# Layer-norm tail of the MLP stage's last block: residual rows held in the idle weight buffers, four statistics slots, and normalisation shared between the Vector, Scalar and Pool engines

A Trainium2 kernel in raw Bass, reviewed for correctness before it was run.

## The reference

~~~python
import math
import jax
import jax.numpy as jnp
from jax import lax
import numpy as np
D_MODEL = 1024
BATCH = 1
SEQ = 2048
DEPTH = 1
DEC_BATCH = 1
DEC_SEQ = 32
PAST_LEN = 512
CHUNK = 64
N_META = 16
META_PAD = CHUNK - N_META
DN_HEADS = 8
DN_DK = 64
DN_DV = 64
DN_QK = DN_HEADS * DN_DK
DN_V = DN_HEADS * DN_DV
CONV_W = 4
CONV_CH = 2 * DN_QK + DN_V
SWA_HEADS = 8
SWA_KV = 2
SWA_G = SWA_HEADS // SWA_KV
SWA_HD = 64
WINDOW = 128
WIN_CHUNKS = WINDOW // CHUNK
N_BUCKETS = 32
MAX_DIST = 128
D_FF = 4 * D_MODEL
MIX_WIDTH = DN_V + SWA_HEADS * SWA_HD
OFF_Z = CONV_CH
OFF_A = OFF_Z + DN_V
OFF_B = OFF_A + DN_HEADS
OFF_SQ = OFF_B + DN_HEADS
OFF_SK = OFF_SQ + SWA_HEADS * SWA_HD
OFF_SV = OFF_SK + SWA_KV * SWA_HD
PROJ_WIDTH = OFF_SV + SWA_KV * SWA_HD
DEEP_ALPHA = (2 * DEPTH) ** 0.25
DEEP_BETA = (8 * DEPTH) ** -0.25
LN_EPS = 1e-5
NORM_EPS = 1e-6
kernel_name = 'hybrid_deltanet_swa_streaming_step'
def layer_norm(x, g, b):
    xf = x.astype(jnp.float32)
    mu = jnp.mean(xf, -1, keepdims=True)
    var = jnp.mean(jnp.square(xf - mu), -1, keepdims=True)
    return ((xf - mu) * lax.rsqrt(var + LN_EPS) * g.astype(jnp.float32) + b.astype(jnp.float32)).astype(x.dtype)
def l2_normalize(x):
    return x * lax.rsqrt(jnp.sum(jnp.square(x), -1, keepdims=True) + NORM_EPS)
def t5_bucket(rel):
    half = N_BUCKETS // 2
    max_exact = half // 2
    n = jnp.abs(rel)
    large = max_exact + (jnp.log(jnp.maximum(n, 1).astype(jnp.float32) / max_exact)
                         / math.log(MAX_DIST / max_exact) * (half - max_exact)).astype(jnp.int32)
    large = jnp.minimum(large, half - 1)
    return jnp.where(rel > 0, half, 0) + jnp.where(n < max_exact, n, large)
def rel_bias(table, n_q, n_k, key_offset):
    rel = (jnp.arange(n_k)[None, :] - key_offset) - jnp.arange(n_q)[:, None]
    b = table.astype(jnp.float32)[t5_bucket(rel)]
    return b.reshape(n_q, n_k, SWA_KV, SWA_G).transpose(2, 3, 0, 1)
def short_conv(x, buf, w):
    L = x.shape[1]
    xp = jnp.concatenate([buf.astype(x.dtype), x], axis=1)
    y = sum(xp[:, j:j + L] * w[j] for j in range(CONV_W))
    return jax.nn.silu(y), xp[:, -(CONV_W - 1):]
def gated_delta_rule(q, k, v, g, beta, S0, chunk):
    B, L, H, DK = q.shape
    DV = v.shape[-1]
    n = L // chunk
    def blk(t):
        return jnp.moveaxis(t.reshape((B, n, chunk, H) + t.shape[3:]), 3, 1)
    q, k, v, g, beta = blk(q), blk(k), blk(v), blk(g), blk(beta)
    G = jnp.cumsum(g, axis=-1)
    idx = jnp.arange(chunk)
    causal = idx[:, None] >= idx[None, :]
    strict = idx[:, None] > idx[None, :]
    decay = jnp.exp(jnp.where(causal, G[..., :, None] - G[..., None, :], -jnp.inf))
    kk = jnp.einsum('bhnid,bhnjd->bhnij', k, k)
    A = jnp.where(strict, beta[..., :, None] * kk * decay, 0.0)
    T = A + jnp.eye(chunk, dtype=A.dtype)
    W = lax.linalg.triangular_solve(T, (beta * jnp.exp(G))[..., None] * k,
                                    left_side=True, lower=True, unit_diagonal=True)
    U = lax.linalg.triangular_solve(T, beta[..., None] * v,
                                    left_side=True, lower=True, unit_diagonal=True)
    qk = jnp.einsum('bhnid,bhnjd->bhnij', q, k) * decay
    q_dec = q * jnp.exp(G)[..., None]
    k_dec = k * jnp.exp(G[..., -1:] - G)[..., None]
    g_tot = jnp.exp(G[..., -1])
    def step(S, xs):
        W_c, U_c, qk_c, qd_c, kd_c, gt_c = xs
        u = U_c - jnp.einsum('bhck,bhkv->bhcv', W_c, S)
        o = jnp.einsum('bhck,bhkv->bhcv', qd_c, S) + jnp.einsum('bhij,bhjv->bhiv', qk_c, u)
        S = gt_c[..., None, None] * S + jnp.einsum('bhck,bhcv->bhkv', kd_c, u)
        return S, o
    xs = tuple(jnp.moveaxis(t, 2, 0) for t in (W, U, qk, q_dec, k_dec, g_tot))
    S, o = lax.scan(step, S0, xs)
    o = jnp.moveaxis(jnp.moveaxis(o, 0, 2), 1, 3).reshape(B, L, H, DV)
    return o, S
def deltanet_mixer(proj, conv_buf, S0, w_conv, a_log, dt_bias, norm_w, front_pad, chunk):
    B, L, _ = proj.shape
    f32 = jnp.float32
    qkv, conv_state = short_conv(proj[..., :CONV_CH], conv_buf, w_conv)
    qkv = qkv.astype(f32)
    q = l2_normalize(qkv[..., :DN_QK].reshape(B, L, DN_HEADS, DN_DK)) * DN_DK ** -0.5
    k = l2_normalize(qkv[..., DN_QK:2 * DN_QK].reshape(B, L, DN_HEADS, DN_DK))
    v = qkv[..., 2 * DN_QK:].reshape(B, L, DN_HEADS, DN_DV)
    a = proj[..., OFF_A:OFF_B].astype(f32)
    b = proj[..., OFF_B:OFF_SQ].astype(f32)
    g = -jnp.exp(a_log.astype(f32)) * jax.nn.softplus(a + dt_bias.astype(f32))
    beta = jax.nn.sigmoid(b)
    def pad(t):
        return jnp.pad(t, ((0, 0), (front_pad, 0)) + ((0, 0),) * (t.ndim - 2))
    o, S = gated_delta_rule(pad(q), pad(k), pad(v), pad(g), pad(beta), S0.astype(f32), chunk)
    o = o[:, front_pad:]
    z = proj[..., OFF_Z:OFF_A].astype(f32).reshape(B, L, DN_HEADS, DN_DV)
    o = o * lax.rsqrt(jnp.mean(jnp.square(o), -1, keepdims=True) + NORM_EPS) \
        * norm_w.astype(f32) * jax.nn.silu(z)
    return o.reshape(B, L, DN_V).astype(proj.dtype), conv_state, S.astype(S0.dtype)
def sink_attention(q, k, v, bias, key_valid, sinks):
    s = jnp.einsum('bnqhgd,bnshd->bnhgqs', q, k).astype(jnp.float32) * SWA_HD ** -0.5 + bias
    s = jnp.where(key_valid[None, :, None, None, None, :], s, -jnp.inf)
    sink = jnp.broadcast_to(sinks.astype(jnp.float32).reshape(SWA_KV, SWA_G)[None, None, :, :, None, None],
                            s.shape[:-1] + (1,))
    p = jax.nn.softmax(jnp.concatenate([s, sink], axis=-1), axis=-1)[..., :-1]
    return jnp.einsum('bnhgqs,bnshd->bnqhgd', p.astype(v.dtype), v)
def swa_prompt(proj, bias, key_valid, sinks):
    B, Lr, _ = proj.shape
    L = Lr + META_PAD
    n = L // CHUNK
    span = WIN_CHUNKS * CHUNK
    q = jnp.pad(proj[..., OFF_SQ:OFF_SK], ((0, 0), (META_PAD, 0), (0, 0)))
    q = q.reshape(B, n, CHUNK, SWA_KV, SWA_G, SWA_HD)
    k = proj[..., OFF_SK:OFF_SV].reshape(B, Lr, SWA_KV, SWA_HD)
    v = proj[..., OFF_SV:PROJ_WIDTH].reshape(B, Lr, SWA_KV, SWA_HD)
    pads = ((0, 0), (META_PAD + span, 0), (0, 0), (0, 0))
    kp, vp = jnp.pad(k, pads), jnp.pad(v, pads)
    kb = jnp.concatenate([kp[:, j * CHUNK:j * CHUNK + L].reshape(B, n, CHUNK, SWA_KV, SWA_HD)
                          for j in range(WIN_CHUNKS + 1)], axis=2)
    vb = jnp.concatenate([vp[:, j * CHUNK:j * CHUNK + L].reshape(B, n, CHUNK, SWA_KV, SWA_HD)
                          for j in range(WIN_CHUNKS + 1)], axis=2)
    o = sink_attention(q, kb, vb, bias, key_valid, sinks).reshape(B, L, SWA_HEADS * SWA_HD)
    return o[:, META_PAD:], k[:, -WINDOW:], v[:, -WINDOW:]
def swa_sample(proj, cache_k, cache_v, bias, sinks):
    B, D, _ = proj.shape
    q = proj[..., OFF_SQ:OFF_SK].reshape(B, 1, D, SWA_KV, SWA_G, SWA_HD)
    k = proj[..., OFF_SK:OFF_SV].reshape(B, D, SWA_KV, SWA_HD)
    v = proj[..., OFF_SV:PROJ_WIDTH].reshape(B, D, SWA_KV, SWA_HD)
    kb = jnp.concatenate([cache_k.astype(k.dtype), k], axis=1)[:, None]
    vb = jnp.concatenate([cache_v.astype(v.dtype), v], axis=1)[:, None]
    valid = jnp.ones((1, kb.shape[2]), bool)
    o = sink_attention(q, kb, vb, bias, valid, sinks)
    return o.reshape(B, D, SWA_HEADS * SWA_HD), k, v
def post_sublayers(h, mix, w_o, ln1_g, ln1_b, w_ff1, w_ff2, ln2_g, ln2_b):
    h = layer_norm(DEEP_ALPHA * h + mix @ w_o, ln1_g, ln1_b)
    f = jnp.square(jax.nn.relu(h @ w_ff1)) @ w_ff2
    return layer_norm(DEEP_ALPHA * h + f, ln2_g, ln2_b)
def setup_inputs(seed: int = 0) -> dict:
    key = jax.random.key(seed)
    ks = jax.random.split(key, 24)
    f32 = jnp.float32
    def nrm(k, shape, s):
        return jax.random.normal(k, shape, f32) * s
    cache_len = min(WINDOW, PAST_LEN)
    dt = jnp.exp(jax.random.uniform(ks[10], (DEPTH, DN_HEADS), f32, math.log(1e-3), math.log(1e-1)))
    return {
        'x_prompt': nrm(ks[0], (BATCH, SEQ, D_MODEL), 1.0),
        'x_sample': nrm(ks[1], (DEC_BATCH, DEC_SEQ, D_MODEL), 1.0),
        'state_delta': nrm(ks[2], (DEPTH, DEC_BATCH, DN_HEADS, DN_DK, DN_DV), 0.125),
        'state_conv': nrm(ks[3], (DEPTH, DEC_BATCH, CONV_W - 1, CONV_CH), 1.0),
        'cache_swa_k': nrm(ks[4], (DEPTH, DEC_BATCH, cache_len, SWA_KV, SWA_HD), 1.0),
        'cache_swa_v': nrm(ks[5], (DEPTH, DEC_BATCH, cache_len, SWA_KV, SWA_HD), 1.0),
        'meta_tokens': nrm(ks[6], (N_META, D_MODEL), 1.0),
        'ln_in_g': 1.0 + nrm(ks[7], (D_MODEL,), 0.02),
        'ln_in_b': nrm(ks[8], (D_MODEL,), 0.02),
        'w_in': nrm(ks[9], (DEPTH, D_MODEL, PROJ_WIDTH), D_MODEL ** -0.5),
        'w_conv': nrm(ks[11], (DEPTH, CONV_W, CONV_CH), CONV_W ** -0.5),
        'dn_a_log': jnp.log(jax.random.uniform(ks[12], (DEPTH, DN_HEADS), f32, 1.0, 16.0)),
        'dn_dt_bias': dt + jnp.log(-jnp.expm1(-dt)),
        'dn_norm': 1.0 + nrm(ks[13], (DEPTH, DN_DV), 0.02),
        'swa_sinks': nrm(ks[14], (DEPTH, SWA_HEADS), 0.5),
        'rel_bias_table': nrm(ks[15], (N_BUCKETS, SWA_HEADS), 0.5),
        'w_o': nrm(ks[16], (DEPTH, MIX_WIDTH, D_MODEL), MIX_WIDTH ** -0.5 * DEEP_BETA),
        'ln1_g': 1.0 + nrm(ks[17], (DEPTH, D_MODEL), 0.02),
        'ln1_b': nrm(ks[18], (DEPTH, D_MODEL), 0.02),
        'w_ff1': nrm(ks[19], (DEPTH, D_MODEL, D_FF), D_MODEL ** -0.5),
        'w_ff2': nrm(ks[20], (DEPTH, D_FF, D_MODEL), D_FF ** -0.5 * DEEP_BETA),
        'ln2_g': 1.0 + nrm(ks[21], (DEPTH, D_MODEL), 0.02),
        'ln2_b': nrm(ks[22], (DEPTH, D_MODEL), 0.02),
    }
def reference(x_prompt, x_sample, state_delta, state_conv, cache_swa_k, cache_swa_v,
              meta_tokens, ln_in_g, ln_in_b, w_in, w_conv, dn_a_log, dn_dt_bias, dn_norm,
              swa_sinks, rel_bias_table, w_o, ln1_g, ln1_b, w_ff1, w_ff2, ln2_g, ln2_b):
    B = x_prompt.shape[0]
    D = x_sample.shape[1]
    Wc = cache_swa_k.shape[2]
    span = WIN_CHUNKS * CHUNK
    meta = jnp.broadcast_to(meta_tokens.astype(x_prompt.dtype)[None], (B, N_META, D_MODEL))
    hp = layer_norm(jnp.concatenate([meta, x_prompt], axis=1), ln_in_g, ln_in_b)
    hs = layer_norm(x_sample, ln_in_g, ln_in_b)
    n_blk = (hp.shape[1] + META_PAD) // CHUNK
    key_idx = jnp.arange(n_blk)[:, None] * CHUNK + jnp.arange(span + CHUNK)[None, :] - span
    prompt_key_valid = key_idx >= META_PAD
    bias_prompt = rel_bias(rel_bias_table, CHUNK, span + CHUNK, span)
    bias_sample = rel_bias(rel_bias_table, D, Wc + D, Wc)
    zero_conv = jnp.zeros((B, CONV_W - 1, CONV_CH), state_conv.dtype)
    zero_S = jnp.zeros((B, DN_HEADS, DN_DK, DN_DV), state_delta.dtype)
    p_S, p_conv, p_k, p_v, s_S, s_conv, s_k, s_v = [], [], [], [], [], [], [], []
    for l in range(DEPTH):
        proj = hp @ w_in[l]
        dn_o, conv_new, S_new = deltanet_mixer(proj, zero_conv, zero_S, w_conv[l], dn_a_log[l],
                                               dn_dt_bias[l], dn_norm[l], META_PAD, CHUNK)
        sw_o, k_rows, v_rows = swa_prompt(proj, bias_prompt, prompt_key_valid, swa_sinks[l])
        hp = post_sublayers(hp, jnp.concatenate([dn_o, sw_o], axis=-1), w_o[l],
                            ln1_g[l], ln1_b[l], w_ff1[l], w_ff2[l], ln2_g[l], ln2_b[l])
        p_S.append(S_new); p_conv.append(conv_new); p_k.append(k_rows); p_v.append(v_rows)
        proj = hs @ w_in[l]
        dn_o, conv_new, S_new = deltanet_mixer(proj, state_conv[l], state_delta[l], w_conv[l], dn_a_log[l],
                                               dn_dt_bias[l], dn_norm[l], 0, D)
        sw_o, k_rows, v_rows = swa_sample(proj, cache_swa_k[l], cache_swa_v[l], bias_sample, swa_sinks[l])
        hs = post_sublayers(hs, jnp.concatenate([dn_o, sw_o], axis=-1), w_o[l],
                            ln1_g[l], ln1_b[l], w_ff1[l], w_ff2[l], ln2_g[l], ln2_b[l])
        s_S.append(S_new); s_conv.append(conv_new); s_k.append(k_rows); s_v.append(v_rows)
    y_prompt = hp[:, N_META:]
    y_sample = hs
    return (y_prompt, y_sample, jnp.stack(p_S), jnp.stack(p_conv), jnp.stack(p_k), jnp.stack(p_v),
            jnp.stack(s_S), jnp.stack(s_conv), jnp.stack(s_k), jnp.stack(s_v))
_drawn_inputs = setup_inputs
def setup_inputs(seed=0):
    import zlib
    import numpy as np
    out = dict(_drawn_inputs(seed))
    spreads = {}
    factors = {'meta_tokens': 4.355,
     'dn_norm': 23.134,
     'swa_sinks': 200.0,
     'rel_bias_table': 9.404,
     'ln1_g': 2.746,
     'ln1_b': 2.782,
     'ln2_g': 21.007,
     'ln2_b': 21.484,
     'cache_swa_k': 5.482,
     'cache_swa_v': 4.147}
    for name, (base, spread) in spreads.items():
        noise = np.random.default_rng([zlib.crc32(name.encode()), seed]).standard_normal(out[name].shape)
        drawn = base * np.exp(spread * noise) if base else spread * noise
        out[name] = jnp.asarray(drawn.astype(out[name].dtype))
    for name, factor in factors.items():
        out[name] = (out[name] * factor).astype(out[name].dtype)
    return out
~~~

## The kernel before

This version passed the check below.

Parts that the change does not touch are left out, as marked.

~~~python
from contextlib import ExitStack
import numpy as np
import concourse.bass as bass
import concourse.mybir as mybir
F32 = mybir.dt.float32
F32R = mybir.dt.float32r
ALU = mybir.AluOpType
ACT = mybir.ActivationFunctionType
AX = mybir.AxisListType
P = 128
D_MODEL = 1024
KT = D_MODEL // P
SEQ, N_META, DEC = 2048, 16, 32
TILES = 18
FRAME = TILES * P
FRONT = P - N_META
REAL = N_META + SEQ + DEC
SAMPLE0 = FRONT + N_META + SEQ
HEADS, HD = 8, 64
CONV_W = 4
CONV_UNITS, Z_UNIT, SQ_UNIT, SK_UNIT, SV_UNIT, AB_UNIT = 12, 12, 16, 20, 21, 22
UNITS = 23
FF = 4 * D_MODEL
FT = FF // P
WINDOW = 128
OUT_ROWS = SEQ + DEC
BLOCK = 416
BLOCKS = OUT_ROWS // BLOCK
LN_TILE = BLOCK // 4
N_BUCKETS, MAX_DIST = 32, 128
ALPHA = 2 ** 0.25
LN_EPS, NORM_EPS = 1e-5, 1e-6
MASKED = -1e30
LEVELS = (2, 4, 8, 16, 32)
CHUNK, SPAN = 64, 256
SKEW = 513
HIDING = (0, 1, TILES - 1)
REL = SPAN + P - 1
# ... lines 39 to 61 left out
class Memory:
    def __init__(self, nc, ctx, stage):
        self.nc, self.ctx, self.stage, self.sems = nc, ctx, stage, []
    def sb(self, name, shape, dt=F32):
        return self.ctx.enter_context(self.nc.sbuf_tensor(f"{self.stage}_{name}", shape, dt))
    def ps(self, name, shape=(P, 512)):
        return self.ctx.enter_context(self.nc.psum_tensor(f"{self.stage}_{name}", list(shape), F32))
    def sem(self, name):
        self.sems.append(self.ctx.enter_context(self.nc.semaphore(f"{self.stage}_{name}")))
# ... lines 71 to 83 left out
def project_stage(nc, io):
    with ExitStack() as ctx:
        m = Memory(nc, ctx, "a")
        NB = 420
        NBLK = [(n, min(NB, REAL - n)) for n in range(0, REAL, NB)]
        HIST = CONV_W - 1
        PRE = HIST + N_META + SEQ + HIST + DEC
        SRC_S = HIST + N_META + SEQ
# ... lines 92 to 110 left out
        HB = len(NBLK)
        CHUNK_COLS = 2 * P
        CHUNKS = REAL // CHUNK_COLS
        REST = REAL - CHUNKS * CHUNK_COLS
# ... lines 115 to 320 left out
        GATE_STEPS = 6
# ... lines 322 to 540 left out
def mix_stage(nc, io):
    with ExitStack() as ctx:
# ... lines 543 to 616 left out
        CONST_DMAS = 9
        LOADS = 7
        L = len(LEVELS)
        DELTA, ATTENTION = range(0, 4), range(4, 8)
# ... lines 621 to 952 left out
        def _(dve):
# ... lines 954 to 972 left out
            def front(t):
# ... lines 974 to 976 left out
                dve.wait_ge(s["gates_copied"], by(t, 1))
                dve.tensor_scalar(neg_beta[:, p, :], gate[:, HEADS:2 * HEADS], -1.0, None, ALU.mult).then_inc(s["beta_done"], 1)
                dve.wait_ge(s["cum_full"], by(t, 1))
                dve.tensor_copy(cum[:, 0, :], one2[:, 0:HEADS]).then_inc(s["cum_copied"], 1)
                dve.tensor_copy(cum_row[:, :], one2[0:HEADS, P:2 * P]).then_inc(s["cum_copied"], 1)
                dve.wait_ge(s["cum_copied"], by(t, 3, 2))
                dve.tensor_scalar(cum[:, 1, :], cum[:, 0, :], -1.0, None, ALU.mult).then_inc(s["cum_copied"], 1)
                for g in range(2):
                    hs = slice(4 * g, 4 * g + 4)
                    dve.wait_ge(s["gb_full"], by(t, 2, g + 1))
                    dve.tensor_tensor(decay[:, hs, :], heads4(inv[g]), per_head(future, 4), ALU.add).then_inc(s["em_done"], 1)
                    at_end = heads4(inv[g])[:, :, P - 1]
                    dve.tensor_tensor(ends[:, 0, hs], at_end, cum[:, 0, hs], ALU.subtract).then_inc(s["em_done"], 1)
                    dve.tensor_copy(ends[:, 1, hs], at_end).then_inc(s["em_done"], 1)
                for g in range(2):
                    dve.wait_ge(s["rnorm_done"], by(t, 2, g + 1))
                    dve.tensor_tensor(hat[:, p, 4 * g:4 * g + 4, :], qkv[:, 4 * g:4 * g + 4, :], at[:, 4 * g:4 * g + 4, :],
                                      ALU.mult).then_inc(s["hat_done"], 1)
                if t.reaches(2):
                    residual(t.plus(-2))
                for g in range(2):
# ... lines 998 to 1004 left out
                    dve.wait_ge(s["at_done"], by(t, 2, g + 1))
                    dve.tensor_tensor(work[:, hs, :], at[:, hs, :], per_head(first_off, 4), ALU.mult).then_inc(s["n_first"], 1)
                    dve.wait_ge(s["n_first"], by(t, 2, g + 1))
                    dve.tensor_tensor(nn[:, p, hs, :], per_head(ident, 4), work[:, hs, :], ALU.subtract).then_inc(s["n_init"], 1)
                dve.wait_ge(s["qk_full"], by(t, 1))
                dve.tensor_tensor(qk[:, p, :, :], heads4(wide2), decay[:, :, :], ALU.mult).then_inc(s["qk_scaled"], 1)
                dve.wait_ge(s["kv_turned"], by(t, 2, 1))
                dve.wait_ge(s["gate_exps"], by(t, 4))
                for g in range(2):
                    hs = slice(4 * g, 4 * g + 4)
                    dve.tensor_tensor(kd[:, p, hs, :], turned_heads(0, g), across(e_left[:, hs], HD), ALU.mult).then_inc(s["kd_done"], 1)
                if t.reaches(1):
                    dve.wait_ge(s["pt_full"], by(t.plus(-1), 2))
# ... lines 1018 to 1020 left out
                for j, ps in ((0, wide1), (1, wide2)):
                    dve.wait_ge(s["scored"], by(t, 2, j + 1))
                    hs = slice(4 * j, 4 * j + 4)
                    dve.scalar_tensor_tensor(probs[:, hs, :], heads4(ps, SPAN), HD ** -0.5,
                                             bias[:, hs, :], ALU.mult, ALU.add).then_inc(s["s_biased"], 1)
            def hide(number):
                dve.wait_ge(s["hidden_in"], 16 * number + 16)
                dve.tensor_tensor(probs[:, :, :], probs[:, :, :], per_head(key_mask[:, :], HEADS), ALU.add).then_inc(s["hidden_done"], 1)
                dve.wait_ge(s["hidden_done"], number + 1)
            def maxima(t):
# ... lines 1031 to 1038 left out
                dve.wait_ge(s["soft_steps"], by(t, 4, 2))
                dve.tensor_scalar(soft[:, 2, :], soft[:, 1, :], -1.0, None, ALU.mult).then_inc(s["soft_steps"], 1)
                dve.tensor_tensor(soft[:, 3, :], sinks[:, :], soft[:, 1, :], ALU.subtract).then_inc(s["soft_steps"], 1)
            def level(t, l, fill_a, fill_b, fill_c=None):
                for g in range(2):
                    dve.wait_ge(s["r_full"], by(t, 2 * L, 2 * l + g + 1))
                    dve.tensor_tensor(work[:, 4 * g:4 * g + 4, :], heads4(inv[g]), per_head(level_mask[l], 4),
                                      ALU.mult).then_inc(s["r_masked"], 1)
                fill_a()
                for g in range(2):
                    dve.wait_ge(s["x_full"], by(t, 2 * L, 2 * l + g + 1))
                    now = odd_blocks(nn[:, t.parity, 4 * g:4 * g + 4, :], l)
                    dve.tensor_tensor(now, now, odd_blocks(heads4(inv[g]), l), ALU.subtract).then_inc(s["n_done"], 1)
                fill_b()
                if fill_c:
                    fill_c()
            def last_level(t):
# ... lines 1056 to 1059 left out
                for g in range(2):
                    hs = slice(4 * g, 4 * g + 4)
                    dve.wait_ge(s["x_end"], by(t, 2, g + 1))
                    dve.tensor_scalar(nn[0:64, t.parity, hs, 64:P], inv[g][0:64, 0:256].rearrange("p (h c) -> p h c", c=64),
                                      -1.0, None, ALU.mult).then_inc(s["n_final"], 1)
            def residue(t, g):
                ps, hs = (one1, one2)[g], slice(4 * g, 4 * g + 4)
                dve.wait_ge(s["ks_full"], by(t, 2, g + 1))
                eg = across(e_cum[:, t.parity, hs], HD)
                dve.tensor_tensor(rn[:, hs, :], heads4(ps, HD)[:, 0:4, :], eg, ALU.mult).then_inc(s["rn_first"], 1)
                dve.tensor_tensor(o[:, hs, :], heads4(ps, HD)[:, 4:8, :], eg, ALU.mult).then_inc(s["qs_scaled"], 1)
                dve.wait_ge(s["rn_first"], by(t, 2, g + 1))
                dve.tensor_tensor(rn[:, hs, :], rn[:, hs, :], v[:, t.parity, hs, :], ALU.subtract).then_inc(s["rn_done"], 1)
            def residue0(t):
                residue(t, 0)
            def residue1(t):
                residue(t, 1)
            def update(t):
                dve.wait_ge(s["y_full"], by(t, 1))
                dve.wait_ge(s["beta_done"], by(t, 1))
                dve.tensor_tensor(u[:, :, :], heads4(one1, HD), across(neg_beta[:, t.parity, :], HD), ALU.mult).then_inc(s["u_done"], 1)
                dve.tensor_tensor(state[:, :, :], state[:, :, :], across(e_end[:, t.parity, :], HD), ALU.mult).then_inc(s["s_scaled"], 1)
            def new_output(t):
                dve.wait_ge(s["oin_full"], by(t, 1))
                dve.wait_ge(s["qs_scaled"], by(t, 2))
                dve.tensor_tensor(o[:, :, :], o[:, :, :], heads4(one2, HD), ALU.add).then_inc(s["o_done"], 1)
            def new_state(t):
                dve.wait_ge(s["snew_full"], by(t, 1))
                dve.wait_ge(s["s_scaled"], by(t, 1))
                dve.tensor_tensor(state[:, :, :], state[:, :, :], one1[:, 0:4 * HD].rearrange("p (a c) -> p a c", c=HD),
                                  ALU.add).then_inc(s["state_done"], 1)
            def sum_squares(t):
                dve.wait_ge(s["o_squared"], by(t, 1))
                dve.tensor_reduce(o_sum[:, 0, :], o_sq[:, :, :], AX.X, ALU.add).then_inc(s["o_summed"], 1)
            def normalise_o(t):
                dve.wait_ge(s["o_rstd"], by(t, 1))
                for g in range(2):
                    out = o_sq[:, :, :].rearrange("p (j g) c -> p g j c", g=2)[:, g, :, :]
                    dve.tensor_tensor(out, o[:, 4 * g:4 * g + 4, :], across(o_sum[:, 1, 4 * g:4 * g + 4], HD),
                                      ALU.mult).then_inc(s["on_done"], 1)
            def gate_o(t):
                dve.wait_ge(s["ont_full"], by(t, 1))
                dve.wait_ge(s["late_in"], by(t, 32))
                if t.reaches(1):
                    dve.wait_ge(s["mix_lo_done"], by(t.plus(-1), 2))
                dve.scalar_tensor_tensor(mixed[:, 0:4, :], heads4(one1), norm_w[:, 0:1], z[:, :, :], ALU.mult, ALU.mult).then_inc(s["mixd_done"], 1)
            def softmax_sums(t):
                dve.wait_ge(s["sink_exp"], by(t, 1))
                dve.tensor_tensor(soft[:, 4, :], soft[:, 4, :], soft[:, 3, :], ALU.add).then_inc(s["soft_end"], 1)
                dve.wait_ge(s["soft_end"], by(t, 2, 1))
                dve.reciprocal(soft[:, 5, :], soft[:, 4, :]).then_inc(s["soft_end"], 1)
            def scale_attention(t):
                dve.wait_ge(s["pv_full"], by(t, 1))
                dve.wait_ge(s["soft_end"], by(t, 2))
                dve.tensor_tensor(attn[:, :, :], heads4(one2, HD), across(soft[:, 5, :], HD), ALU.mult).then_inc(s["attn_scaled"], 1)
            def residual(t):
                dve.wait_ge(s["wo_full"], by(t, 1))
                dve.wait_ge(s["h1_done"], by(t, 1))
                dve.scalar_tensor_tensor(x1[:, :], res[:, :], ALPHA, wide1[:, :], ALU.mult, ALU.add).then_inc(s["resid_done"], 1)
            def norm_stats(t):
                dve.wait_ge(s["resid_done"], by(t, 1))
                for k in range(2):
                    dve.bn_stats(stats[:, k, :], x1[:, k * 512:(k + 1) * 512]).then_inc(s["ln_halves"], 1)
                dve.wait_ge(s["ln_halves"], by(t, 2))
                pass_waits(dve, s["passed"])
                dve.bn_aggr(mean_var[:, :], stats[:, :, :]).then_inc(s["ln_stats"], 1)
            def norm_shift(t):
                dve.wait_ge(s["ln_rstd"], by(t, 1))
                dve.scalar_tensor_tensor(small[:, 2:3], mean_var[:, 0:1], -1.0, small[:, 1:2], ALU.mult, ALU.mult).then_inc(s["ln_shift"], 1)
            def norm_gain(t):
                dve.wait_ge(s["ln_norm"], by(t, 1))
                dve.tensor_tensor(x1[:, :], x1[:, :], gain[:, :], ALU.mult).then_inc(s["ln_gain"], 1)
            def nothing():
                pass
# ... lines 1134 to 1167 left out
        def _(act):
# ... lines 1169 to 1174 left out
            def front(t):
# ... lines 1176 to 1181 left out
                for g in range(2):
# ... lines 1183 to 1187 left out
                    if g == 0:
                        act.activation(at[:, hs, :], at[:, hs, :], ACT.Exp, scale=-0.5, bias=consts[:, 2:3]).then_inc(s["rnorm_done"], 1)
                    else:
                        act.activation(at[:, hs, :], at[:, hs, :], ACT.Exp, scale=-0.5).then_inc(s["rnorm_done"], 1)
                act.wait_ge(s["cum_copied"], by(t, 3))
                for g in range(2):
# ... lines 1194 to 1199 left out
                for half in range(2):
                    rows = slice(64 * half, 64 * half + 64)
                    act.activation(e_end[rows, p, :], ends[rows, 1, 4 * half:4 * half + 4], ACT.Exp).then_inc(s["gate_exps"], 1)
                act.wait_ge(s["qk_scaled"], by(t, 1))
                for g in range(2):
# ... lines 1205 to 1233 left out
            def rstd_o(t):
                act.wait_ge(s["o_summed"], by(t, 1))
                act.activation(o_sum[:, 1, :], o_sum[:, 0, :], ACT.Ln, scale=1.0 / HD, bias=consts[:, 1:2]).then_inc(s["o_logged"], 1)
                act.wait_ge(s["o_logged"], by(t, 1))
                act.activation(o_sum[:, 1, :], o_sum[:, 1, :], ACT.Exp, scale=-0.5).then_inc(s["o_rstd"], 1)
            def split_attention(t):
                act.wait_ge(s["attn_mixed"], by(t, 1))
# ... lines 1241 to 1251 left out
            def norm_rstd(t):
                act.wait_ge(s["ln_stats"], by(t, 1))
                act.activation(small[:, 0:1], mean_var[:, 1:2], ACT.Ln, bias=consts[:, 0:1]).then_inc(s["ln_log"], 1)
                act.wait_ge(s["ln_log"], by(t, 1))
                act.activation(small[:, 1:2], small[:, 0:1], ACT.Exp, scale=-0.5).then_inc(s["ln_rstd"], 1)
            def normalise(t):
                act.wait_ge(s["ln_shift"], by(t, 1))
                act.activation(x1[:, :], x1[:, :], ACT.Identity, bias=small[:, 2:3], scale=small[:, 1:2]).then_inc(s["ln_norm"], 1)
            def step(t):
                p, pp = t.plus(-1), t.plus(-2)
# ... lines 1262 to 1312 left out
        @block.gpsimd
        def _(pool):
            def step(t):
                if t.reaches(1):
# ... lines 1317 to 1320 left out
                    low(p, DELTA, 2)
            def low(t, rows, count):
                at = slice(rows[0], rows[-1] + 1)
                pool.wait_ge(s["mix_hi_done"], by(t, 2, count))
                pool.tensor_tensor(mix_lo[:, at, :], mixed[:, at, :], mix_hi[:, at, :].bitcast(F32), ALU.subtract).then_inc(s["mix_lo_done"], 1)
            def h1_rows(t):
                pool.wait_ge(s["ln_gain"], by(t, 1))
                pool.wait_ge(s["h1t_full"], by(t, 1))
                pool.wait_ge(s["h1_out"], by(t, 16))
                pool.tensor_tensor(h1[:, :], x1[:, :], shift[:, :], ALU.add).then_inc(s["h1_done"], 1)
            over_tiles(pool, step)
            end = Tile(TILES // 2 - 1, 1, False)
# ... lines 1333 to 1336 left out
def mlp_stage(nc, io):
    with ExitStack() as ctx:
        m = Memory(nc, ctx, "c")
        UNITS1, UNITS2 = FT, FT
        PER = UNITS1 + UNITS2
        QUARTERS, LN_TILES = 4, 4
        GROUP = UNITS1 // LN_TILES
        TOK = LN_TILE
        BUFFERS = 4
        piece = m.sb("piece", [P, 2, BLOCK])
        h_hi, h_lo = m.sb("h_hi", [P, KT, BLOCK], F32R), m.sb("h_lo", [P, KT, BLOCK], F32R)
        mid_hi, mid_lo = m.sb("mid_hi", [P, FT, BLOCK], F32R), m.sb("mid_lo", [P, FT, BLOCK], F32R)
        positive, square = m.sb("positive", [P, BLOCK]), m.sb("square", [P, 2, BLOCK])
        spare = m.sb("spare", [P, 7])
        raw = m.sb("raw", [P, BUFFERS, KT, P])
        w_hi, w_lo = m.sb("w_hi", [P, 2, KT, P], F32R), m.sb("w_lo", [P, 2, KT, P], F32R)
        out = m.sb("out", [P, KT, BLOCK])
        x, y = m.sb("x", [TOK, 2, D_MODEL]), m.sb("y", [TOK, D_MODEL])
        gain, shift = m.sb("gain", [TOK, D_MODEL]), m.sb("shift", [TOK, D_MODEL])
        ident, eps = m.sb("ident", [P, P]), m.sb("eps", [P, 1])
        stats, mean_var = m.sb("stats", [TOK, 2, 2, 6]), m.sb("mean_var", [TOK, 2, 2])
        small = m.sb("small", [TOK, 2, 3])
        bank1 = [m.ps(f"bank1{p}") for p in range(2)]
        bank2 = [m.ps(f"bank2{p}") for p in range(2)]
        turned = [m.ps(f"turned{p}", (P, D_MODEL)) for p in range(2)]
        first_in = [m.sem(f"first_in{half}") for half in range(2)]
        consts_in, eps_set, passed = m.sem("consts_in"), m.sem("eps_set"), m.sem("passed")
        raw_in = [m.sem(f"raw_in{p}") for p in range(BUFFERS)]
        piece_in = [m.sem(f"piece_in{p}") for p in range(2)]
        w_hi_done, w_lo_done = m.sem("w_hi_done"), m.sem("w_lo_done")
        h_hi_done, h_lo_done = m.sem("h_hi_done"), m.sem("h_lo_done")
        positive_done = m.sem("positive_done")
        product_done, squared = m.sem("product_done"), m.sem("squared")
        mid_hi_done, mid_lo_done = m.sem("mid_hi_done"), m.sem("mid_lo_done")
        res_in = [m.sem(f"res_in{p}") for p in range(2)]
        out_done, out_turned, resid_done = m.sem("out_done"), m.sem("out_turned"), m.sem("resid_done")
        ln_halves, ln_stats, ln_log, ln_rstd = m.sem("ln_halves"), m.sem("ln_stats"), m.sem("ln_log"), m.sem("ln_rstd")
        ln_shift, ln_norm, ln_gain = m.sem("ln_shift"), m.sem("ln_norm"), m.sem("ln_gain")
        y_done, y_out = m.sem("y_done"), m.sem("y_out")
        ctx.callback(m.clear_semaphores)
        block = ctx.enter_context(nc.Block())
        FREE = 4
        counted_ahead = (w_lo_done, product_done, squared, out_done, resid_done, y_done)
        def one(i):
            return slice(i, i + 1) if isinstance(i, int) else bass.ds(i, 1)
        def tokens(first, n):
            return slice(first, first + n) if isinstance(first, int) else bass.ds(first, n)
        def over_blocks(engine, step):
            step(0, False, True)
            with engine.Fori(1, BLOCKS - 1) as b:
                step(b, True, True)
            step(BLOCKS - 1, True, False)
        @block.sync
        def _(sp):
            for half in range(2):
                ks = slice(4 * half, 4 * half + 4)
                sp.dma_start(out[:, ks, :], io["h1_cols"][:, ks, P:P + BLOCK]).then_inc(first_in[half], 16)
            def load_constants():
                for dst, src in ((gain, io["ln2_g"].partition_broadcast(TOK)), (shift, io["ln2_b"].partition_broadcast(TOK)),
                                 (ident, io["ident"])):
                    sp.dma_start(dst[:, :], src).then_inc(consts_in, 16)
            def load(u, p, number):
                sp.wait_ge(w_lo_done, FREE + number + 1 - BUFFERS)
                sp.dma_start(raw[:, p, :, :], io["w_ff"][one(u)].rearrange("o p k n -> (o p) k n")).then_inc(raw_in[p], 16)
            def load_piece(b, k, p):
                sp.wait_ge(h_lo_done, b * KT + k - 1)
                sp.dma_start(piece[:, p, :], io["h1_cols"][:, one(k), tokens(P + b * BLOCK, BLOCK)]
                             .rearrange("p o c -> p (o c)")).then_inc(piece_in[p], 16)
            def load_res(b, i, p):
                sp.wait_ge(y_done, FREE + b * LN_TILES + i - 1)
                sp.dma_start(x[:, p, :], io["h1_rows"][tokens(P + b * BLOCK + i * TOK, TOK), :]).then_inc(res_in[p], 16)
            def store(b, i):
                sp.wait_ge(y_done, FREE + b * LN_TILES + i + 1)
                sp.dma_start(io["y"][tokens(b * BLOCK + i * TOK, TOK), :], y[:, :]).then_inc(y_out, 16)
            def step(b, norm, more):
                with sp.Fori(0, LN_TILES // 2) as i2:
                    for p in range(2):
                        i = i2 * 2 + p
                        if norm:
                            load_res(b - 1, i, p)
                        for u in range(GROUP):
                            load(i * GROUP + u, u % BUFFERS, b * PER + i * GROUP + u)
                        if norm:
                            store(b - 1, i)
                if not norm:
                    load_constants()
                with sp.Fori(0, KT // 2) as c2:
                    for c in range(2):
                        if more:
                            load_piece(b + 1, c2 * 2 + c, c)
                        for q in range(QUARTERS):
                            u = c * QUARTERS + q + c2 * 8 + UNITS1
                            load(u, q, b * PER + u)
            over_blocks(sp, step)
            for i in range(2):
                load_res(BLOCKS - 1, i, i)
            for i in range(LN_TILES):
                store(BLOCKS - 1, i)
                if i < 2:
                    load_res(BLOCKS - 1, i + 2, i)
            sp.wait_ge(y_out, 16 * BLOCKS * LN_TILES + 16)
        @block.tensor
        def _(pe):
            def unit(n, place, psum, src_hi, src_lo, start, stop):
                pe.wait_ge(w_lo_done, FREE + n + 1)
                for k in range(KT):
                    last = three_products(pe, psum[:, 0:BLOCK], w_hi[:, place % 2, k, :], w_lo[:, place % 2, k, :],
                                          src_hi[:, k, :], src_lo[:, k, :], start and k == 0, stop and k == KT - 1)
                last.then_inc(product_done, 1)
            def turn(b, i):
                p = i % 2
                pe.wait_ge(out_done, FREE + (b + 1) * KT)
                pe.wait_ge(consts_in, 48)
                pe.wait_ge(resid_done, FREE + b * LN_TILES + i - 1)
                for c in range(KT):
                    last = pe.transpose(turned[p][0:TOK, c * P:c * P + P], out[:, c, i * TOK:i * TOK + TOK], ident[:, :])
                last.then_inc(out_turned, 1)
            def step(b, norm, more):
                pe.wait_ge(h_lo_done, (b + 1) * KT)
                for i in range(LN_TILES):
                    if norm:
                        turn(b - 1, i)
                    with pe.Fori(0, GROUP // BUFFERS) as j:
                        for p in range(BUFFERS):
                            done = b * UNITS1 + i * GROUP + j * BUFFERS + p
                            pe.wait_ge(squared, FREE + done - 1)
                            unit(b * PER + i * GROUP + j * BUFFERS + p, p, bank1[p % 2], h_hi, h_lo, True, True)
                with pe.Fori(0, KT // 2) as c2:
                    for c in range(2):
                        pe.wait_ge(out_done, FREE + b * KT + c2 * 2 + c - 1)
                        for q in range(QUARTERS):
                            pe.wait_ge(mid_lo_done, b * UNITS1 + (q + 1) * KT)
                            unit(b * PER + UNITS1 + c2 * 8 + c * QUARTERS + q, q, bank2[c],
                                 mid_hi[:, q * KT:q * KT + KT, :], mid_lo[:, q * KT:q * KT + KT, :],
                                 q == 0, q == QUARTERS - 1)
            over_blocks(pe, step)
            for i in range(LN_TILES):
                turn(BLOCKS - 1, i)
        @block.gpsimd
        def _(pool):
            with pool.Fori(0, BLOCKS * PER // BUFFERS) as i:
                for p in range(BUFFERS):
                    pool.wait_ge(w_hi_done, i * BUFFERS + p + 1)
                    pool.tensor_tensor(w_lo[:, p % 2, :, :], raw[:, p, :, :], w_hi[:, p % 2, :, :].bitcast(F32),
                                       ALU.subtract).then_inc(w_lo_done, 1)
        @block.scalar
        def _(act):
            act.preload_act_table_set("natural_log_exp_and_others")
            act.wait_ge(eps_set, 1)
            def high(n, fill, p):
                act.wait_ge(raw_in[p], fill * 16 + 16)
                act.wait_ge(product_done, FREE + n - 1)
                act.activation(w_hi[:, p % 2, :, :], raw[:, p, :, :], ACT.Copy).then_inc(w_hi_done, 1)
            def rstd(b, i, p):
                n = b * LN_TILES + i + 1
                act.wait_ge(ln_stats, n)
                act.activation(small[:, p, 0:1], mean_var[:, p, 1:2], ACT.Ln, bias=eps[0:TOK, :]).then_inc(ln_log, 1)
                act.wait_ge(ln_log, n)
                act.activation(small[:, p, 1:2], small[:, p, 0:1], ACT.Exp, scale=-0.5).then_inc(ln_rstd, 1)
            def normalise(b, i, p):
                act.wait_ge(ln_shift, b * LN_TILES + i + 1)
                act.activation(x[:, p, :], x[:, p, :], ACT.Identity, bias=small[:, p, 2:3], scale=small[:, p, 1:2]).then_inc(ln_norm, 1)
            def step(b, norm, more):
                with act.Fori(0, LN_TILES // 2) as i2:
                    for p in range(2):
                        i = i2 * 2 + p
                        for u in range(GROUP):
                            high(b * PER + i * GROUP + u, b * (PER // BUFFERS) + i * (GROUP // BUFFERS) + u // BUFFERS,
                                 u % BUFFERS)
                            if norm and u == 3:
                                rstd(b - 1, i, p)
                                normalise(b - 1, i, p)
                with act.Fori(0, UNITS2 // BUFFERS) as j:
                    for u in range(BUFFERS):
                        high(b * PER + UNITS1 + j * BUFFERS + u, (b * PER + UNITS1) // BUFFERS + j
                             if isinstance(b, int) else b * (PER // BUFFERS) + UNITS1 // BUFFERS + j, u)
            for k in range(KT):
                act.wait_ge(first_in[k // 4], 16)
                act.activation(h_hi[:, k, :], out[:, k, :], ACT.Copy).then_inc(h_hi_done, 1)
            over_blocks(act, step)
            for i in range(LN_TILES):
                rstd(BLOCKS - 1, i, i % 2)
                normalise(BLOCKS - 1, i, i % 2)
        @block.vector
        def _(dve):
            dve.memset(eps[:, :], LN_EPS).then_inc(eps_set, 1)
            for p, ahead in enumerate(counted_ahead):
                dve.memset(spare[:, p:p + 1], 0.0).then_inc(ahead, FREE)
            dve.memset(spare[:, 6:7], 0.0).then_inc(y_out, 16)
            def split_piece(b, k, half, p):
                n = b * KT + k + 1
                dve.wait_ge(piece_in[p], half * 16 + 16)
                dve.tensor_copy(h_hi[:, one(k), :], piece[:, p:p + 1, :]).then_inc(h_hi_done, 1)
                dve.wait_ge(h_hi_done, n)
                dve.tensor_tensor(h_lo[:, one(k), :], piece[:, p:p + 1, :], h_hi[:, one(k), :].bitcast(F32),
                                  ALU.subtract).then_inc(h_lo_done, 1)
            def split_mid(b, f, u):
                p, n = u % 2, b * UNITS1 + f + 1
                dve.wait_ge(product_done, FREE + b * PER + f + 1)
                src = bank1[p][:, 0:BLOCK]
                dve.tensor_scalar(positive[:, :], src, 0.0, None, ALU.max).then_inc(positive_done, 1)
                dve.wait_ge(positive_done, n)
                dve.scalar_tensor_tensor(square[:, p, :], src, 0.0, positive[:, :], ALU.max, ALU.mult).then_inc(squared, 1)
                dve.wait_ge(squared, FREE + n)
                dve.tensor_copy(mid_hi[:, one(f), :], square[:, p:p + 1, :]).then_inc(mid_hi_done, 1)
                dve.wait_ge(mid_hi_done, n)
                dve.tensor_tensor(mid_lo[:, one(f), :], square[:, p:p + 1, :], mid_hi[:, one(f), :].bitcast(F32),
                                  ALU.subtract).then_inc(mid_lo_done, 1)
            def statistics(b, i, p, pair):
                n = b * LN_TILES + i + 1
                dve.wait_ge(res_in[p], (b * 2 + pair + 1) * 16)
                dve.wait_ge(out_turned, n)
                dve.scalar_tensor_tensor(x[:, p, :], x[:, p, :], ALPHA, turned[p][0:TOK, :], ALU.mult, ALU.add).then_inc(resid_done, 1)
                dve.wait_ge(resid_done, FREE + n)
                for k in range(2):
                    dve.bn_stats(stats[:, p, k, :], x[:, p, k * 512:(k + 1) * 512]).then_inc(ln_halves, 1)
                dve.wait_ge(ln_halves, n * 2)
                pass_waits(dve, passed)
                dve.bn_aggr(mean_var[:, p, :], stats[:, p, :, :]).then_inc(ln_stats, 1)
            def norm_shift(b, i, p):
                dve.wait_ge(ln_rstd, b * LN_TILES + i + 1)
                dve.scalar_tensor_tensor(small[:, p, 2:3], mean_var[:, p, 0:1], -1.0, small[:, p, 1:2], ALU.mult, ALU.mult).then_inc(ln_shift, 1)
            def norm_scale(b, i, p):
                n = b * LN_TILES + i + 1
                dve.wait_ge(ln_norm, n)
                dve.wait_ge(consts_in, 48)
                dve.tensor_tensor(x[:, p, :], x[:, p, :], gain[:, :], ALU.mult).then_inc(ln_gain, 1)
                dve.wait_ge(ln_gain, n)
                dve.wait_ge(y_out, n * 16)
                dve.tensor_tensor(y[:, :], x[:, p, :], shift[:, :], ALU.add).then_inc(y_done, 1)
            def step(b, norm, more):
                with dve.Fori(0, LN_TILES // 2) as i2:
                    for i in range(2):
                        for u in range(GROUP):
                            split_mid(b, i2 * 2 * GROUP + i * GROUP + u, u)
                            if norm and u == 0:
                                statistics(b - 1, i2 * 2 + i, i, i2)
                            if norm and u == 1:
                                norm_shift(b - 1, i2 * 2 + i, i)
                            if norm and u == 2:
                                norm_scale(b - 1, i2 * 2 + i, i)
                with dve.Fori(0, KT // 2) as c2:
                    for c in range(2):
                        if more:
                            dve.wait_ge(product_done, FREE + b * PER + UNITS1)
                            split_piece(b + 1, c2 * 2 + c, b * (KT // 2) + c2, c)
                        dve.wait_ge(product_done, FREE + b * PER + UNITS1 + c2 * 8 + (c + 1) * QUARTERS)
                        dve.tensor_copy(out[:, one(c2 * 2 + c), :], bank2[c][:, 0:BLOCK].unsqueeze(1)).then_inc(out_done, 1)
            for k in range(KT):
                dve.wait_ge(h_hi_done, k + 1)
                dve.tensor_tensor(h_lo[:, k, :], out[:, k, :], h_hi[:, k, :].bitcast(F32), ALU.subtract).then_inc(h_lo_done, 1)
            over_blocks(dve, step)
            for pair in range(LN_TILES // 2):
                for p in range(2):
                    statistics(BLOCKS - 1, pair * 2 + p, p, pair)
                for p in range(2):
                    norm_shift(BLOCKS - 1, pair * 2 + p, p)
                    norm_scale(BLOCKS - 1, pair * 2 + p, p)
def layout(inputs):
    a = {k: np.asarray(v) for k, v in inputs.items()}
    f = np.float32
    out = {}
    out["x"] = np.concatenate([np.zeros((FRONT, D_MODEL), f), a["meta_tokens"], a["x_prompt"][0], a["x_sample"][0],
                               np.zeros((FRAME - SAMPLE0 - DEC, D_MODEL), f)])
    w = a["w_in"][0]
    off_a, off_b, off_sq = 2048, 2056, 2064
    off_sk, off_sv = 2576, 2704
    cols = [w[:, 0:2048]]
    for t in range(4):
        cols += [w[:, off_sq + 64 * t:off_sq + 64 * t + 64], w[:, off_sq + 256 + 64 * t:off_sq + 320 + 64 * t]]
    cols += [w[:, off_sk:off_sv], w[:, off_sv:off_sv + 128]]
    even_odd = [0, 2, 4, 6, 1, 3, 5, 7]
    cols += [w[:, off_a:off_b][:, even_odd], np.zeros((D_MODEL, 24), f), w[:, off_b:off_sq][:, even_odd],
             np.zeros((D_MODEL, 88), f)]
    w = np.concatenate(cols, axis=1)
    out["w_in"] = w.reshape(KT, P, UNITS, P).transpose(2, 1, 0, 3)
# ... lines 1613 to 1637 left out
    out["norm_w"] = np.tile(a["dn_norm"][0], 2).reshape(P, 1)
# ... lines 1639 to 1647 left out
SCRATCH = {"skew": (HEADS, P, SKEW), "h1_rows": (FRAME, D_MODEL), "h1_cols": (P, KT, FRAME),
           "h_rows": (FRAME, D_MODEL), "proj": (AB_UNIT, P, FRAME), "gates": (2 * HEADS, FRAME)}
OUTPUTS = {"y": (OUT_ROWS, D_MODEL), "state_prompt": (P, 4, HD), "state_sample": (P, 4, HD), "k_prompt": (P, P), "v_prompt": (P, P),
# ... lines 1651 to 1656 left out
def kernel(**inputs):
# ... lines 1658 to 1661 left out
    io = {name: nc.dram_tensor(f"in_{name}", array.shape, F32, kind="ExternalInput").ap()
          for name, array in arrays.items()}
    for name, shape in SCRATCH.items():
        io[name] = nc.dram_tensor(f"scratch_{name}", shape, F32, kind="Internal").ap()
    for name, shape in OUTPUTS.items():
        io[name] = nc.dram_tensor(f"out_{name}", shape, F32, kind="ExternalOutput").ap()
# ... lines 1668 to 1670 left out
    def states(s):
        return s.transpose(1, 0, 2).reshape(1, 1, HEADS, HD, HD)
    def rows(s, n):
        return s[:, :n].T.reshape(1, 1, n, 2, HD)
    def history(s):
# ... lines 1676 to 1682 left out
~~~

## The change

After the last block there are no more weights to stream, so the four `raw` buffers are free to hold the four 104-row residual tiles at once. The tail loads all four as soon as each buffer is released, and it normalises them in place without passing through the two `x` slots and the single `y` buffer. The Vector engine computes the statistics and `(row - mean) * gain`. The Scalar engine then multiplies tiles 0 to 2 by the reciprocal deviation and Pool adds `shift`, while the Vector engine finishes tile 3 itself, so the engines overlap and the drain at the end becomes shorter.

~~~diff
--- before.py
+++ after.py
@@ -1353,10 +1353,10 @@
         out = m.sb("out", [P, KT, BLOCK])
         x, y = m.sb("x", [TOK, 2, D_MODEL]), m.sb("y", [TOK, D_MODEL])
         gain, shift = m.sb("gain", [TOK, D_MODEL]), m.sb("shift", [TOK, D_MODEL])
         ident, eps = m.sb("ident", [P, P]), m.sb("eps", [P, 1])
-        stats, mean_var = m.sb("stats", [TOK, 2, 2, 6]), m.sb("mean_var", [TOK, 2, 2])
-        small = m.sb("small", [TOK, 2, 3])
+        stats, mean_var = m.sb("stats", [TOK, LN_TILES, 2, 6]), m.sb("mean_var", [TOK, LN_TILES, 2])
+        small = m.sb("small", [TOK, LN_TILES, 3])
         bank1 = [m.ps(f"bank1{p}") for p in range(2)]
         bank2 = [m.ps(f"bank2{p}") for p in range(2)]
         turned = [m.ps(f"turned{p}", (P, D_MODEL)) for p in range(2)]
         first_in = [m.sem(f"first_in{half}") for half in range(2)]
@@ -1372,16 +1372,21 @@
         out_done, out_turned, resid_done = m.sem("out_done"), m.sem("out_turned"), m.sem("resid_done")
         ln_halves, ln_stats, ln_log, ln_rstd = m.sem("ln_halves"), m.sem("ln_stats"), m.sem("ln_log"), m.sem("ln_rstd")
         ln_shift, ln_norm, ln_gain = m.sem("ln_shift"), m.sem("ln_norm"), m.sem("ln_gain")
         y_done, y_out = m.sem("y_done"), m.sem("y_out")
+        last_in = [m.sem(f"last_in{i}") for i in range(LN_TILES)]
+        last_centred, last_scaled = m.sem("last_centred"), m.sem("last_scaled")
+        last_shifted, final_done = m.sem("last_shifted"), m.sem("final_done")
         ctx.callback(m.clear_semaphores)
         block = ctx.enter_context(nc.Block())
         FREE = 4
         counted_ahead = (w_lo_done, product_done, squared, out_done, resid_done, y_done)
         def one(i):
             return slice(i, i + 1) if isinstance(i, int) else bass.ds(i, 1)
         def tokens(first, n):
             return slice(first, first + n) if isinstance(first, int) else bass.ds(first, n)
+        def last_rows(i):
+            return raw[0:TOK, i, :, :].rearrange("t k n -> t (k n)")
         def over_blocks(engine, step):
             step(0, False, True)
             with engine.Fori(1, BLOCKS - 1) as b:
                 step(b, True, True)
@@ -1427,14 +1432,18 @@
                         for q in range(QUARTERS):
                             u = c * QUARTERS + q + c2 * 8 + UNITS1
                             load(u, q, b * PER + u)
             over_blocks(sp, step)
-            for i in range(2):
-                load_res(BLOCKS - 1, i, i)
+            first = (BLOCKS - 1) * BLOCK
             for i in range(LN_TILES):
-                store(BLOCKS - 1, i)
-                if i < 2:
-                    load_res(BLOCKS - 1, i + 2, i)
+                sp.wait_ge(w_lo_done, FREE + BLOCKS * PER - BUFFERS + i + 1)
+                sp.dma_start(last_rows(i), io["h1_rows"][P + first + i * TOK:P + first + (i + 1) * TOK, :]).then_inc(last_in[i], 16)
+            for i in range(LN_TILES):
+                if i < LN_TILES - 1:
+                    sp.wait_ge(last_shifted, i + 1)
+                else:
+                    sp.wait_ge(final_done, 1)
+                sp.dma_start(io["y"][first + i * TOK:first + (i + 1) * TOK, :], last_rows(i)).then_inc(y_out, 16)
             sp.wait_ge(y_out, 16 * BLOCKS * LN_TILES + 16)
         @block.tensor
         def _(pe):
             def unit(n, place, psum, src_hi, src_lo, start, stop):
@@ -1478,8 +1487,11 @@
                 for p in range(BUFFERS):
                     pool.wait_ge(w_hi_done, i * BUFFERS + p + 1)
                     pool.tensor_tensor(w_lo[:, p % 2, :, :], raw[:, p, :, :], w_hi[:, p % 2, :, :].bitcast(F32),
                                        ALU.subtract).then_inc(w_lo_done, 1)
+            for i in range(LN_TILES - 1):
+                pool.wait_ge(last_scaled, i + 1)
+                pool.tensor_tensor(last_rows(i), last_rows(i), shift[:, :], ALU.add).then_inc(last_shifted, 1)
         @block.scalar
         def _(act):
             act.preload_act_table_set("natural_log_exp_and_others")
             act.wait_ge(eps_set, 1)
@@ -1514,10 +1526,13 @@
                 act.wait_ge(first_in[k // 4], 16)
                 act.activation(h_hi[:, k, :], out[:, k, :], ACT.Copy).then_inc(h_hi_done, 1)
             over_blocks(act, step)
             for i in range(LN_TILES):
-                rstd(BLOCKS - 1, i, i % 2)
-                normalise(BLOCKS - 1, i, i % 2)
+                rstd(BLOCKS - 1, i, i)
+                if i < LN_TILES - 1:
+                    act.wait_ge(ln_rstd, (BLOCKS - 1) * LN_TILES + i + 1)
+                    act.wait_ge(last_centred, i + 1)
+                    act.activation(last_rows(i), last_rows(i), ACT.Identity, scale=small[:, i, 1:2]).then_inc(last_scaled, 1)
         @block.vector
         def _(dve):
             dve.memset(eps[:, :], LN_EPS).then_inc(eps_set, 1)
             for p, ahead in enumerate(counted_ahead):
@@ -1541,19 +1556,18 @@
                 dve.tensor_copy(mid_hi[:, one(f), :], square[:, p:p + 1, :]).then_inc(mid_hi_done, 1)
                 dve.wait_ge(mid_hi_done, n)
                 dve.tensor_tensor(mid_lo[:, one(f), :], square[:, p:p + 1, :], mid_hi[:, one(f), :].bitcast(F32),
                                   ALU.subtract).then_inc(mid_lo_done, 1)
-            def statistics(b, i, p, pair):
+            def statistics(b, i, bank, rows, slot):
                 n = b * LN_TILES + i + 1
-                dve.wait_ge(res_in[p], (b * 2 + pair + 1) * 16)
                 dve.wait_ge(out_turned, n)
-                dve.scalar_tensor_tensor(x[:, p, :], x[:, p, :], ALPHA, turned[p][0:TOK, :], ALU.mult, ALU.add).then_inc(resid_done, 1)
+                dve.scalar_tensor_tensor(rows, rows, ALPHA, turned[bank][0:TOK, :], ALU.mult, ALU.add).then_inc(resid_done, 1)
                 dve.wait_ge(resid_done, FREE + n)
                 for k in range(2):
-                    dve.bn_stats(stats[:, p, k, :], x[:, p, k * 512:(k + 1) * 512]).then_inc(ln_halves, 1)
+                    dve.bn_stats(stats[:, slot, k, :], rows[:, k * 512:(k + 1) * 512]).then_inc(ln_halves, 1)
                 dve.wait_ge(ln_halves, n * 2)
                 pass_waits(dve, passed)
-                dve.bn_aggr(mean_var[:, p, :], stats[:, p, :, :]).then_inc(ln_stats, 1)
+                dve.bn_aggr(mean_var[:, slot, :], stats[:, slot, :, :]).then_inc(ln_stats, 1)
             def norm_shift(b, i, p):
                 dve.wait_ge(ln_rstd, b * LN_TILES + i + 1)
                 dve.scalar_tensor_tensor(small[:, p, 2:3], mean_var[:, p, 0:1], -1.0, small[:, p, 1:2], ALU.mult, ALU.mult).then_inc(ln_shift, 1)
             def norm_scale(b, i, p):
@@ -1569,9 +1583,10 @@
                     for i in range(2):
                         for u in range(GROUP):
                             split_mid(b, i2 * 2 * GROUP + i * GROUP + u, u)
                             if norm and u == 0:
-                                statistics(b - 1, i2 * 2 + i, i, i2)
+                                dve.wait_ge(res_in[i], ((b - 1) * 2 + i2 + 1) * 16)
+                                statistics(b - 1, i2 * 2 + i, i, x[:, i, :], i)
                             if norm and u == 1:
                                 norm_shift(b - 1, i2 * 2 + i, i)
                             if norm and u == 2:
                                 norm_scale(b - 1, i2 * 2 + i, i)
@@ -1585,14 +1600,17 @@
             for k in range(KT):
                 dve.wait_ge(h_hi_done, k + 1)
                 dve.tensor_tensor(h_lo[:, k, :], out[:, k, :], h_hi[:, k, :].bitcast(F32), ALU.subtract).then_inc(h_lo_done, 1)
             over_blocks(dve, step)
-            for pair in range(LN_TILES // 2):
-                for p in range(2):
-                    statistics(BLOCKS - 1, pair * 2 + p, p, pair)
-                for p in range(2):
-                    norm_shift(BLOCKS - 1, pair * 2 + p, p)
-                    norm_scale(BLOCKS - 1, pair * 2 + p, p)
+            for i in range(LN_TILES):
+                rows = last_rows(i)
+                dve.wait_ge(last_in[i], 16)
+                statistics(BLOCKS - 1, i, i % 2, rows, i)
+                dve.wait_ge(ln_stats, (BLOCKS - 1) * LN_TILES + i + 1)
+                dve.scalar_tensor_tensor(rows, rows, mean_var[:, i, 0:1], gain[:, :], ALU.subtract, ALU.mult).then_inc(last_centred, 1)
+            dve.wait_ge(ln_rstd, BLOCKS * LN_TILES)
+            dve.wait_ge(last_centred, LN_TILES)
+            dve.scalar_tensor_tensor(rows, rows, small[:, i, 1:2], shift[:, :], ALU.mult, ALU.add).then_inc(final_done, 1)
 def layout(inputs):
     a = {k: np.asarray(v) for k, v in inputs.items()}
     f = np.float32
     out = {}
~~~

## The check

The check is the build for the chip, then a run in the instruction-level simulator with its race detector on. The run must end, and the outputs must be finite and agree with the reference within bounds. The ways it can end:

A. it passes
B. a data race: two accesses to the same memory (SBUF, PSUM or DRAM) that nothing orders, a PSUM bank conflict among them
C. a semaphore race: a wait that different increments can meet, or an increment or clear that is not ordered with a wait and can change what the wait sees
D. deadlock or hang: instructions wait on each other for ever, whether the build finds the cycle, the simulator stops, or the run times out
E. NaN or inf turns up in an output or on the way
F. wrong values: finite, but they differ from the reference by more than the check allows
G. a read of memory that was never written or still holds another tile's data, or an access out of bounds
H. the build refuses the kernel: no space, an operand or instruction that the hardware rules do not allow, or a check of the builder such as low-precision accumulation
I. the chip stops the program with an error

## The review, before the run

Constants: BLOCKS = 5, PER = 64, BUFFERS = 4, LN_TILES = 4, TOK = 104, FREE = 4.

**Reuse of `raw` (highest risk).** Buffer i last holds unit 316+i. Act reads it in `high`. Pool reads it after `pool.wait_ge(w_hi_done, ...)` and increments `w_lo_done` to 4+316+i+1 = 321+i. SP waits for `FREE + BLOCKS * PER - BUFFERS + i + 1` = 321+i. Pool's increment therefore covers both readers and the earlier weight DMA, and this is the same ordering that `load` already uses. The highest wait, 324, equals the total of 4+320.

**Chain on each tile.**
- The load signals its own `last_in[i]`, and Vector waits for 16.
- Vector writes the residual and waits for `resid_done`. It runs both `bn_stats`, waits for `ln_halves`, runs `bn_aggr`, waits for `ln_stats`, and then writes the centred rows in place. Every same-engine dependence has a wait; the Trainium skill's VectorE page says that its DRAIN does not make a read-after-write safe.
- Act waits for `last_centred` at i+1, Pool for `last_scaled` at i+1, and SP for `last_shifted` at i+1. Each of these semaphores has one producing engine, working in order.
- Tile 3 skips Act and Pool. Vector waits for `ln_rstd` at 20 and `last_centred` at 4, and SP waits for `final_done`. The names `rows` and `i` left over from the loop both mean tile 3, as intended.

**`shift` and `gain`.** Pool never waits for `consts_in` itself. Vector waited for 48 in `norm_scale` during blocks 1 to 4, and Pool is reached through `last_centred` and then `last_scaled`. The order is transitive and complete.

**Slots.** `stats`, `mean_var` and `small` now have four slots.
- Tail slots 0 and 1 were last used by block 3, tiles 2 and 3. Vector's `norm_shift` waited for `ln_rstd`, so Act had finished with `mean_var`.
- `norm_scale` waited for `ln_norm` before the tail's `ln_stats`, so Act's read of the old scale precedes the new write.
- Slots 2 and 3 are written before they are read.

**Counts.**
- `resid_done`, `ln_stats`, `ln_rstd` and `out_turned` still run to 20 tiles (plus FREE for `resid_done`).
- `y_done`, `ln_shift`, `ln_norm` and `ln_gain` stop at 16 tiles, and no remaining wait asks for more.
- `res_in`: the wait moved to the caller as `((b - 1) * 2 + i2 + 1) * 16`, the same value as before.
- `y_out`: 16 from the memset plus 20 stores of 16 gives 336, which is the final wait.

**Several stores on one `y_out`.** The tail stores and block 3's last store can be in flight together. The skill's DMA page warns that partial counts mix in that case. The last intermediate wait is 256 in `norm_scale`, and every tail store comes after it through `last_centred`. Only the full total is awaited later, so no wait can be met by the wrong increments.

**PSUM.** `statistics` uses bank `i % 2`, which matches `turn`. PE's `turn(4, 2)` waits for `resid_done` at 21, which tail tile 0 provides. The two `turned` tensors occupy separate banks.

**Deadlock.** SP's loads need only Pool's last weight splits. Vector waits on Act only for the final `ln_rstd`. PE waits on Vector's residual two tiles back. There is no cycle.

**Shapes and space.** `last_rows(i)` is a contiguous [104, 1024] view starting at partition 0, and all Vector input pairs start in one quadrant. `first` is 1664, so the stores end at row 2080. SBUF grows by 136 bytes to about 208,816 per partition, against roughly 212,992 usable by the skill's SBUF page. The eight added semaphores are made through `m.sem` before `clear_semaphores` runs.

**Builder.** `ACT.Identity` with a pointer scale and default bias is a new combination. Pointer scales and default biases are each used already (`normalise`, and the `Exp` calls).

**Numerics.** `((x - mean) * gain) * rstd + shift` differs from the old order only in rounding. The variance input and `eps` are unchanged.

The least trusted place is the shared `y_out` beside the reuse of `raw`. Both close by count.

A 93%, B 2%, C 2%, D 1%, E 0.3%, F 0.7%, G 0.3%, H 0.6%, I 0.1%

Forecast: A.

## The result

The version passed the check.

## An earlier try

An earlier version of this change failed with a data race:

~~~text
RaceCondition: Single-core race (core 0)
READ(c_small) without proper synchronization with prior op WRITE(c_small) which is Activation instruction #1672, but this READ is only synchronized with Activation instructions through #1671.
Prior Instruction I-11167 : ACT Activation wait:S[c_ln_log]>=17 out=[dt.float32@c_small_set+1:[[12, 104], [1, 1]]] in=[dt.float32@c_small_set:[[12, 104], [1, 1]], 0, -0.5, 0] func=ActivationFunctionType.Exp  update:S[c_ln_rstd]++1
Current Instruction I-11169 : ACT Activation wait:S[c_last_centred]>=1 out=[dt.float32@c_raw_set:[[4096, 104], [1, 1024]]] in=[dt.float32@c_raw_set:[[4096, 104], [1, 1024]], 0, dt.float32@c_small_set+1:[[12, 104], [1, 1]], 0] func=ActivationFunctionType.Identity  update:S[c_last_scaled]++1
~~~

From that version to this one:

~~~diff
--- before.py
+++ after.py
@@ -1523,18 +1523,19 @@
                         high(b * PER + UNITS1 + j * BUFFERS + u, (b * PER + UNITS1) // BUFFERS + j
                              if isinstance(b, int) else b * (PER // BUFFERS) + UNITS1 // BUFFERS + j, u)
             for k in range(KT):
                 act.wait_ge(first_in[k // 4], 16)
                 act.activation(h_hi[:, k, :], out[:, k, :], ACT.Copy).then_inc(h_hi_done, 1)
             over_blocks(act, step)
             for i in range(LN_TILES):
                 rstd(BLOCKS - 1, i, i)
                 if i < LN_TILES - 1:
+                    act.wait_ge(ln_rstd, (BLOCKS - 1) * LN_TILES + i + 1)
                     act.wait_ge(last_centred, i + 1)
                     act.activation(last_rows(i), last_rows(i), ACT.Identity, scale=small[:, i, 1:2]).then_inc(last_scaled, 1)
         @block.vector
         def _(dve):
             dve.memset(eps[:, :], LN_EPS).then_inc(eps_set, 1)
             for p, ahead in enumerate(counted_ahead):
                 dve.memset(spare[:, p:p + 1], 0.0).then_inc(ahead, FREE)
             dve.memset(spare[:, 6:7], 0.0).then_inc(y_out, 16)
             def split_piece(b, k, half, p):
~~~

## Which parts matter

Each of these was run through the same check:

- the change without its part at lines 1431 to 1436 (from `for i in range(2):`) of the kernel before: deadlocked ("DeadlockException: Deadlock detected! / simulate(): machine quiescent with 26 timeline(s) still parked — deadlock: /   core 0 I-10557: parked on DeviceAcquire { device: Engine { engine: PE, component: WAIT_STAGE }, role: OTHER, parts: DeviceParts { mask: 65535, mode: 0 } }")
- the change without its part at lines 1545 to 1555 (from `def statistics(b, i, p, pair):`) of the kernel before: was refused by the build ("AssertionError: assertion failed: bass.cur_block.is_none() /   line 1687, in kernel: build(nc, io) /   line 1675, in build: mlp_stage(nc, io)")
- the change without its part at lines 1573 to 1594 (from `statistics(b - 1, i2 * 2 + i, i, i2)`) of the kernel before: was refused by the build ("AssertionError: assertion failed: bass.cur_block.is_none() /   line 1682, in kernel: build(nc, io) /   line 1670, in build: mlp_stage(nc, io)")

## Why

**Act reading its own reciprocal deviation.** For tail tiles 0 to 2, Act writes `small[:, i, 1:2]` with the `Exp` in `rstd` and then uses it as the pointer scale of the `Identity` pass. Before the change, Vector stood between the two. `norm_shift` waited for `ln_rstd` and raised `ln_shift`, and `normalise` waited for `ln_shift`. The new tail drops `norm_shift`, so that path is gone.

The earlier try had only `act.wait_ge(last_centred, i + 1)`, and Vector raises `last_centred` without looking at `ln_rstd`. The detector reported the scale read as unordered with the `Exp` that waits for `S[c_ln_log]>=17`. That is 16 + 0 + 1, tail tile 0. The present version adds `act.wait_ge(ln_rstd, (BLOCKS - 1) * LN_TILES + i + 1)`, and that line is the only difference printed between the two versions. Program order on one engine was not enough.

**Weight buffers reused as rows.** `raw[:, i]` last holds unit 316 + i. Act reads it first, and Pool waits for `w_hi_done` before its own read. Pool then raises `w_lo_done` to 4 + 316 + i + 1 = 321 + i. SP waits for `FREE + BLOCKS * PER - BUFFERS + i + 1`, which is also 321 + i. A wait one lower would let the DMA write while Pool may still be reading (not run).

**New semaphores must have their producers.** With the old SP tail kept, the run deadlocked.
- SP's two `load_res` calls need `y_done` at 19 and 20. The count reaches 4 + 16 = 20, so both pass. `store(BLOCKS - 1, 0)` then needs 21, which only `norm_scale` could supply, and the new Vector tail no longer calls it.
- Vector stands at `dve.wait_ge(last_in[i], 16)` for tile 0, which nothing increments.
- PE passes `turn(BLOCKS - 1, 1)` at `resid_done` 20. It stops at `turn(BLOCKS - 1, 2)`, which needs 21 from Vector's tile 0.

The message names a PE wait stage, which fits, but PE is a follower. These positions are counted from the code; the tool did not print them.

**Signature and callers.** The two build refusals come from mixing the old and new `statistics`: five arguments to a four-parameter function, or four to a five-parameter one. The printed assertion about `cur_block` is probably raised while the block is unwinding and hides that mismatch. These runs say nothing about ordering.

**Statistics slots.** In the tail Vector no longer waits for Act between tiles. With two slots, Vector's `bn_aggr` for tile 2 could overwrite `mean_var` while Act's `Ln` for tile 0 still has to read it. `LN_TILES` slots remove that (not run). The trace's row step of 12 for `c_small` confirms four slots of three values.

**Rows in place.** `last_centred` orders Vector before Act, `last_scaled` Act before Pool, and `last_shifted` Pool before the store. Tile 3 stays on Vector, which waits for `ln_rstd` at 20 and `last_centred` at 4; `final_done` then releases SP. The formula is the old normalisation in another order of operations.

**Store count.** `y_out` gets 16 from the memset and 16 from each of 20 stores, 336 in all, which is the final wait.

The evidence does not settle whether each remaining wait is needed alone, nor how much time the new tail saves.

## On a chip

The pass leaves timing open, and nothing shown measures the tail on a chip. The wait the earlier try lacked should not be dismissed as a simulator formality: the Trainium skill's page "VectorE: DVE Perf Modes" reports, measured on trn2, that a ScalarE accumulator output used as the next op's `scale` operand with no semaphore is read stale. A plain ACTIVATE result used as the scale, here with a wait on `last_centred` between the two, is a close but not identical case.

## The review in hindsight

The forecast was right. The `raw` release was decided by computing 321 + i on both sides, and the store count by reaching 336 on both sides; both hold.

There is one real flaw. The chain says "Act waits for `last_centred` at i+1" and stops there. It never names `act.wait_ge(ln_rstd, (BLOCKS - 1) * LN_TILES + i + 1)`, the line that separates this version from the one that raced. "Every same-engine dependence has a wait" stands in the item on Vector, and no such check is written out for Act's `Exp` followed by its `Identity`. With that sentence read as being about Vector, the same review text would have fitted the failing version. Following the pointer scale `small[:, i, 1:2]` back to its writer would have shown a read on Act of what Act had just written.

The place named as least trusted, the shared `y_out` beside the reuse of `raw`, was not where the earlier try broke.

## What to carry to other kernels

When a step that ran on another engine is taken out of a chain, list the orderings it carried by the way. Here Vector's `norm_shift` had ordered Act's `Exp` before Act's own later read. Follow every operand of each rewritten instruction back to its writer, `[P, 1]` scale and bias pointers included, and find a wait that covers that writer, or a chain of waits that leads back to it; this holds even when both run on one engine other than PE, where an explicit drain also serves. When a tail moves to new semaphores, also check that every old wait left in place still has someone to raise its count.
